# A change to a kernel

A Trainium2 kernel in raw Bass. Each change is traced through the code before it is run; then its result is given, and at the end why.

## The inputs

From the reference program:

~~~python
D_MODEL = 1024
BATCH = 1
SEQ = 256
DEPTH = 1
D_FF = 2816
HEAD_DIM = 64
NSA_HEADS = 8
NSA_KV_GROUPS = 2
NSA_HPG = NSA_HEADS // NSA_KV_GROUPS
CMP_BLOCK = 32
CMP_STRIDE = 16
CMP_HIDDEN = 256
SEL_BLOCK = 64
SEL_TOP_N = 16
SEL_Q_BLOCK = 64
WINDOW = 512
WIN_Q_BLOCK = 128
FOX_HEADS = 8
FOX_Q_BLOCK = 128
MEM_LEN = 256
MEM_HEADS = 4
MEM_HEAD_DIM = D_MODEL // MEM_HEADS
NUM_BUCKETS = 32
MAX_DISTANCE = 128
RMS_EPS = 1e-6
NEG_INF = -1e30
FORCE_BONUS = 1e4
NSA_Q = NSA_HEADS * HEAD_DIM
NSA_KV = NSA_KV_GROUPS * HEAD_DIM
FOX_W = FOX_HEADS * HEAD_DIM
IN_SPLITS = (NSA_Q, NSA_KV, NSA_KV, NSA_KV, NSA_KV, NSA_KV, NSA_KV, 3 * NSA_HEADS,
             FOX_W, FOX_W, FOX_W, FOX_HEADS, D_MODEL, D_MODEL)
IN_WIDTH = NSA_Q + 6 * NSA_KV + 3 * NSA_HEADS + 3 * FOX_W + FOX_HEADS + 2 * D_MODEL
DEPTH_2 = 2
N_A_LAYERS = DEPTH_2 // 2
N_B_LAYERS = DEPTH_2 - N_A_LAYERS
RWKV_HEADS = D_MODEL // HEAD_DIM
GN_EPS = 64e-5
N_Q_HEADS = D_MODEL // HEAD_DIM
N_KV_HEADS = 2
def setup_inputs(seed=0):
    out = dict(first_inputs(seed))
    for name, value in second_inputs(seed + 1).items():
        if name != "x":
            out[name + "_2"] = value
    return out
def setup_inputs(seed=0):
    import zlib
    import numpy as np
    out = dict(_drawn_inputs(seed))
    spreads = {}
    factors = {'ffn1_norm': 4.266,
     'mix_norm': 4.044,
     'cmp_pos_k': 4.257,
     'mem_q_norm': 8.0,
     'mem_kv_norm': 8.0,
     'ffn2_norm': 5.422,
     'ln_mix_2': 2.677,
     'a_w1_2': 8.0,
     'a_w2_2': 8.0,
     'a_gn_g_2': 5.337,
     'a_gn_b_2': 4.672,
     'kv_norm_2': 8.0,
     'k_gain_2': 8.0,
     'b_q_gain_2': 8.0,
     'b_sinks_2': 45.44}
    for name, (base, spread) in spreads.items():
        noise = np.random.default_rng([zlib.crc32(name.encode()), seed]).standard_normal(out[name].shape)
        drawn = base * np.exp(spread * noise) if base else spread * noise
        out[name] = __import__('jax').numpy.asarray(drawn.astype(out[name].dtype))
    for name, factor in factors.items():
        out[name] = (out[name] * factor).astype(out[name].dtype)
    return out
~~~

## The kernel

This version passes the check below. Parts that the changes do not touch are left out, as marked.

~~~python
from contextlib import ExitStack
import numpy as np
import concourse.bass as bass
from concourse import mybir
P = 128
SEQ = 256
TT = SEQ // P
D = 1024
KC = D // P
HD = 64
D_FF = 2816
D_FF2 = 4 * D
HEADS = 8
GROUPS = 2
HPG = HEADS // GROUPS
CMP_STRIDE, CMP_BLOCK = 16, 32
NCMP = SEQ // CMP_STRIDE - 1
# ... lines 18 to 20 left out
PAIRS = RH // 2
C = 32
NCH = SEQ // C
# ... lines 24 to 32 stand in the diff
ALU = mybir.AluOpType
ACT = mybir.ActivationFunctionType
AX = mybir.AxisListType.X
# ... lines 36 to 41 left out
FIRST = {}
# ... lines 43 to 46 left out
TILES = _at
RAW = [FIRST[name] + n for name, count in (("cmp", 4), ("lora", 2)) for n in range(count)]
CUT = [g for g in range(TILES) if g not in RAW]
# ... lines 50 to 62 left out
    out, at = {}, 0
# ... lines 64 to 72 left out
        self.handle, self.total, self.base = handle, 0, 0
    def one(self, n=1):
        self.total += n
        return self.handle, n
# ... lines 77 to 85 left out
class Chain:
    def __init__(self, eng, signal):
        self.eng, self.steps = eng, signal
    def done(self, ins):
        ins.then_inc(*self.steps.one())
        self.eng.wait_ge(self.steps.handle, self.steps.total)
def build(nc, a, out, stop=None):
    ctx = ExitStack()
    with ctx:
# ... lines 95 to 97 left out
        def sig(name):
            if name not in signals:
                signals[name] = Signal(ctx.enter_context(nc.semaphore(name)))
            return signals[name]
        def sb(stack, name, shape, dtype=F32):
            return stack.enter_context(nc.sbuf_tensor(name, shape, dtype))
        def pair(stack, name, shape):
            return tuple(sb(stack, f"{name}_{part}{nc.next_id()}", shape, F32R) for part in ("hi", "lo"))
        def stage():
            for s in signals.values():
                s.base = s.total
# ... lines 109 to 115 stand in the diff
        e.stat = sb(ctx, "stat", [P, 8])
        e.ps = ctx.enter_context(nc.psum_tensor("ps", [P, 8, 512], F32))
        e.loaded = [Signal(ctx.enter_context(nc.semaphore(f"tile_loaded{i}"))) for i in range(RING)]
        e.tile_hi = Signal(ctx.enter_context(nc.semaphore("tile_hi_ready")))
        e.tile_lo = Signal(ctx.enter_context(nc.semaphore("tile_lo_ready")))
        e.tile_done = Signal(ctx.enter_context(nc.semaphore("tile_done")))
        e.f_dram = nc.dram_tensor("f_dram", [8, 512], F32, kind="Internal").ap()
        e.n_dram = nc.dram_tensor("n_dram", [NCH, RH, C, C], F32, kind="Internal").ap()
        e.t_dram = nc.dram_tensor("t_dram", [NCH, RH, C, C], F32, kind="Internal").ap()
        stages = [
            ("load", lambda: load_stage(e)),
            ("ffn1", lambda: ffn_stage(e, "ffn1", "ffn1_norm", D_FF, True)),
            ("mixer", lambda: mixer_section(e, ctx, stop)),
# ... lines 129 to 147 left out
def place_in_cut(g):
    return g - sum(r < g for r in RAW)
def feed(e, sp, upto):
    last = min(TILES, upto + RING)
    while e.issued < last:
# ... lines 153 to 194 stand in the diff
def product(pe, out, left, right, start, stop):
    pe.matmul(out, left[0], right[0], start=start, stop=False)
    pe.matmul(out, left[0], right[1], start=False, stop=False)
    return pe.matmul(out, left[1], right[0], start=False, stop=stop)
def cut(pair, *index):
    return tuple(part[index] for part in pair)
ALL = slice(None)
# ... lines 202 to 228 stand in the diff
            xs = e.x[:, t, half * 512:(half + 1) * 512]
            if scale == 1.0:
                dve.tensor_tensor(xs, e.ps[:, bank0 + 2 * t + half, :], xs, ALU.add)
            else:
                dve.scalar_tensor_tensor(out=xs, in0=e.ps[:, bank0 + 2 * t + half, :], scalar=scale, in1=xs,
                                         op0=ALU.mult, op1=ALU.add)
def split_scaled(e, act, dve, factor, dst, tmp, whole=None):
    turned, scaled, headed = e.sig("x_turned"), e.sig("x_scaled"), e.sig("x_hi_ready")
    def place(n):
        t, half = n // 2, n % 2
        return ALL, slice(4 * half, 4 * half + 4), span(t, P)
    if act is not None:
        for n in range(4):
            act.wait_ge(*scaled.at(n + 1))
            act.activation(dst[0][place(n)], tmp[:, n], ACT.Copy).then_inc(*headed.one())
        return
    for n in range(5):
# ... lines 246 to 249 left out
        if n >= 1:
            dve.wait_ge(*headed.at(n))
            dve.tensor_tensor(dst[1][place(n - 1)], tmp[:, n - 1], dst[0][place(n - 1)].bitcast(F32), ALU.subtract)
def norm_stage(e, gain, src=None, dst=None, plain=False):
    e.stage()
    nc = e.nc
    src = e.x if src is None else src
# ... lines 257 to 260 left out
    with nc.Block() as block, ExitStack() as stack:
# ... lines 262 to 264 left out
        def _(act):
            for t in range(TT):
                act.activation(xn[:, t, :], src[:, t, :], ACT.Square,
# ... lines 268 to 274 stand in the diff
        def _(dve):
            link = Chain(dve, chain)
# ... lines 277 to 281 left out
            for t in range(TT):
                dve.tensor_scalar(xn[:, t, :], src[:, t, :], e.stat[:, 6 + t:7 + t], None,
                                  ALU.mult).then_inc(*normed.one())
            if plain:
                for n in range(4):
                    t, half = n // 2, n % 2
                    dve.wait_ge(*turned.at(n + 1))
                    dve.tensor_tensor(dst[:, 4 * half:4 * half + 4, span(t, P)],
# ... lines 290 to 296 stand in the diff
                t, half = n // 2, n % 2
                if half == 0:
                    pe.wait_ge(*normed.at(t + 1))
                for k in range(4):
                    tr = pe.transpose(e.ps[:, n, span(k, P)], xn[:, t, span(4 * half + k, P)], const(e, "ident"))
                tr.then_inc(*turned.one())
def ffn_stage(e, section, gain, width, gated):
    with ExitStack() as stack:
        hT = e.pair(stack, "hT", [P, KC, SEQ])
        norm_stage(e, gain, None, hT)
        ffn_products(e, section, hT, width, gated)
def ffn_products(e, section, hT, width, gated):
    e.stage()
    nc = e.nc
    steps = width // 256
    per = 3 if gated else 2
    g0 = FIRST[section]
    depth = 3
# ... lines 315 to 323 stand in the diff
        tmp = e.sb(stack, f"gate{nc.next_id()}", [P, 2, 2 * SEQ])
        def slot(part, j):
            at = 2 * (j % depth)
            return part[:, at:at + 2, :].rearrange("p m n -> p (m n)")
        @block.sync
        def _(sp):
            feed(e, sp, g0 + per * steps)
        @block.tensor
        def _(pe):
            def down(j):
                pe.wait_ge(*hidden_ready.at(j + 1))
                row_to_natural(e, pe, down_tile(j), hid, 2 * (j % depth), 4, j == 0, j == steps - 1)
            for j in range(steps):
                if j >= 2:
# ... lines 338 to 346 stand in the diff
                tile_after(e, act, up_tile(j, 0))
                if j >= 2:
# ... lines 349 to 351 left out
                heads_before(e, act, up_tile(j, per - 2) + 1)
                act.wait_ge(*whole_ready.at(j + 1))
# ... lines 354 to 361 stand in the diff
                if gated:
                    tile_after(e, dve, up_tile(j, 1))
                else:
# ... lines 365 to 371 stand in the diff
                dve.tensor_tensor(slot(hid[1], j), whole[:, j % 2, :], slot(hid[0], j).bitcast(F32),
# ... lines 373 to 380 stand in the diff
    nc = e.nc
    by = {"scalar": e.sig("act_evacuated"), "vector": e.sig("dve_evacuated")}
    counts, order = {"scalar": 0, "vector": 0}, []
    for job in jobs:
        counts[job[3]] += 1
        order.append(counts[job[3]])
    def evacuate_all(eng, kind):
# ... lines 388 to 394 stand in the diff
        def _(sp):
            feed(e, sp, jobs[-1][0] + 1)
        @block.tensor
        def _(pe):
            for n, (g, product, src, _, _) in enumerate(jobs):
                if n >= 8:
                    pe.wait_ge(*by[jobs[n - 8][3]].at(order[n - 8]))
                product(e, pe, g, src, n % 8)
# ... lines 403 to 408 left out
def out_stage(e, section, src):
    e.stage()
    g0 = FIRST[section]
# ... lines 412 to 482 left out
def attention_stage(e, units, fillers=(), hT=None, wide=False):
# ... lines 484 to 491 left out
    with nc.Block() as block, ExitStack() as stack:
# ... lines 493 to 540 left out
        def _(act):
            for step in range(n + 1):
# ... lines 543 to 551 left out
                if step < len(fillers):
                    g, dst = fillers[step]
                    tile_after(e, act, g)
                    act.activation(dst, e.ps[:, 7, :], ACT.Copy).then_inc(*filled.one())
                u = step - 1
                if u >= 0:
# ... lines 558 to 561 left out
                    src = e.ps[:, 4:6, :].rearrange("p b n -> p (b n)")[:, 0:width]
                    act.activation(pT[:, u % 2, 0:width], src, ACT.Copy).then_inc(*copied.one())
# ... lines 564 to 627 left out
        m.o_nsa = e.pair(stack, "o_nsa", [P, 4, SEQ])
        m.o_fox = e.pair(stack, "o_fox", [P, 4, SEQ])
# ... lines 630 to 648 left out
def bias_stage(e, m):
    e.stage()
    nc = e.nc
    loaded, stored, back, table_done, cmp_done, copied, flipped = (
        e.sig(x) for x in ("load0", "load1", "load2", "bias_row_ready", "cmp_bias_ready", "bias_row_copied",
                           "bias_flipped"))
    with nc.Block() as block, ExitStack() as stack:
# ... lines 656 to 661 left out
        def _(sp):
            sp.dma_start(buckets[:, :], e.a.buckets).then_inc(*loaded.one(16))
            sp.dma_start(table[:, :], e.a.table).then_inc(*loaded.one(16))
            sp.dma_start(flip[:, :], e.a.flip).then_inc(*loaded.one(16))
# ... lines 666 to 670 left out
        def _(pe):
            pe.wait_ge(*loaded.at(48))
# ... lines 673 to 695 left out
def mixer_projections(e, m):
    g = FIRST["mix"]
    flat = lambda v: v.rearrange("p m n -> p (m n)")
    def to_pairs(act, bank):
        for kind in range(2):
            for group in range(GROUPS):
                src = bank[group * HD:(group + 1) * HD, kind * SEQ:(kind + 1) * SEQ]
                act.activation(m.pairs_kv[kind][0:HD, group, :], src, ACT.Copy)
                last = act.activation(m.pairs_kv[kind][HD:P, group, 0:SEQ - 1], src[:, 1:SEQ], ACT.Copy)
# ... lines 705 to 772 left out
def compress_stage(e, m):
    e.stage()
    nc = e.nc
    g0 = FIRST["cmp"]
    NB = GROUPS * NCMP
# ... lines 778 to 781 left out
    with nc.Block() as block, ExitStack() as stack:
        blocks = [e.sb(stack, f"cmp_blocks{n}", [P, 16, GROUPS, NCMP]) for n in range(2)]
        hidden = [e.sb(stack, f"cmp_hidden{n}", [P, 2, NB]) for n in range(2)]
# ... lines 785 to 788 left out
        def _(sp):
            feed(e, sp, g0 + 4)
        @block.tensor
        def _(pe):
            for kind in range(2):
# ... lines 794 to 806 stand in the diff
                mm = pe.matmul(e.ps[0:HD, 4, 0:NB], w2k[:, mt, :], hidden[0][:, mt, :], start=(mt == 0), stop=(mt == 1))
            mm.then_inc(*kc_done.one())
            pe.wait_ge(*gelu_done.at(2))
            for g in range(GROUPS):
                for mt in range(2):
                    mm = pe.matmul(e.ps[0:NCMP, 5, g * HD:(g + 1) * HD], hidden[1][:, mt, g * NCMP:(g + 1) * NCMP],
                                   w2v[:, mt, :], start=(mt == 0), stop=(mt == 1))
# ... lines 814 to 829 left out
        def _(act):
            for kind in range(2):
                tile_after(e, act, g0 + 2 * kind + 1)
                act.activation(hidden[kind][:, :, :], e.ps[:, 2 * kind:2 * kind + 2, 0:NB],
                               ACT.Gelu_apprx_tanh).then_inc(*gelu_done.one())
            act.wait_ge(*sub_ready.at(1))
            act.activation(pc[:, :, :, :].rearrange("p t h c -> p (t h c)"),
                           pc[:, :, :, :].rearrange("p t h c -> p (t h c)"), ACT.Exp).then_inc(*exp_done.one())
            heads_before(e, act, g0 + 5)
        @block.vector
        def _(dve):
            link = Chain(dve, chain)
            for kind in range(2):
                pos = small(e, "pos_k" if kind == 0 else "pos_v")
                for half in range(2):
                    src = m.pairs_kv[kind][:, :, 16 * half:16 * half + 240].rearrange("p g (c s) -> p s g c", s=16)[:, 0:16:2]
                    x = dve.tensor_tensor(
                        blocks[kind][:, 8 * half:8 * half + 8], src,
# ... lines 848 to 851 left out
            dve.tensor_copy(kcT[HD:P, :], e.ps[0:HD, 4, NCMP:NB]).then_inc(*kc_copied.one())
# ... lines 853 to 865 left out
            dve.tensor_tensor(rows, rows, over(st[:, 0, :]), ALU.subtract).then_inc(*sub_ready.one())
# ... lines 867 to 873 left out
            link.done(x)
            dve.tensor_tensor(rows, rows, over(st[:, 3, :]), ALU.mult).then_inc(*weights_ready.one())
            dve.wait_ge(*turned.at(1))
            dve.tensor_copy(m.pcT[:, :, :].rearrange("p h n -> p (h n)"),
                            e.ps[0:NCMP, 0:4, :].rearrange("p b n -> p (b n)"))
            rests_before(e, dve, g0 + 5)
def nsa_unit(e, m, t, i):
    keys, cols = keys_of(t)
    def scores(pe, banks):
        for kind in range(2):
            for g in range(GROUPS):
                mm = pe.matmul(banks[g][:, kind, 0:keys], m.q[g * HD:(g + 1) * HD, i, t * P:(t + 1) * P],
                               m.ksw[g * HD:(g + 1) * HD, kind, 0:keys], start=True, stop=True)
# ... lines 887 to 892 left out
    def values(pe, pT, out):
        lasts = []
        for g in range(GROUPS):
            dst = out[g * HD:(g + 1) * HD, 0:P]
            for kind in range(2):
                for kb in range(t + 1):
                    at = kind * P + g * HD
                    pe.matmul(dst, m.vsw[:, kb, at:at + HD], pT[:, 2 * g + kind, kb, :],
                              start=(kind == 0 and kb == 0), stop=False)
            lasts.append(pe.matmul(dst, m.vc[:, g, :], m.pcT[:, g * HPG + i, t * P:(t + 1) * P],
# ... lines 903 to 908 left out
def fox_unit(e, m, t, j):
    keys, cols = keys_of(t)
    minus = const(e, "minus_head").rearrange("p (h n) -> p h n", h=HEADS)
    def scores(pe, banks):
        for cc in range(2):
            for par in range(2):
                pair = 2 * j + cc
# ... lines 916 to 940 left out
def up_stage(e, m):
    e.stage()
    nc = e.nc
    g0 = FIRST["up"]
    sig_done, y_done, headed, chain = (e.sig(x) for x in ("sigmoid_done", "y_done", "x_hi_ready", "dve_step"))
    flat = lambda v: v.rearrange("p m n -> p (m n)")
    with nc.Block() as block, ExitStack() as stack:
        part = e.sb(stack, "y_fox", [P, 2, 512])
        y = e.sb(stack, "y_whole", [P, 2, 512])
        @block.sync
        def _(sp):
            feed(e, sp, g0 + 4)
        @block.scalar
        def _(act):
            heads_before(e, act, g0 + 1)
# ... lines 956 to 959 left out
            for n in range(4):
                heads_before(e, act, g0 + n + 1)
                act.wait_ge(*y_done.at(n + 1))
                act.activation(flat(m.hT[0][:, 2 * n:2 * n + 2, :]), y[:, n % 2, :], ACT.Copy).then_inc(*headed.one())
        @block.tensor
        def _(pe):
# ... lines 966 to 978 stand in the diff
            def rest(n):
                dve.wait_ge(*headed.at(n + 1))
                dve.tensor_tensor(flat(m.hT[1][:, 2 * n:2 * n + 2, :]), y[:, n % 2, :],
                                  flat(m.hT[0][:, 2 * n:2 * n + 2, :]).bitcast(F32), ALU.subtract)
            for n in range(4):
                tile_after(e, dve, g0 + n)
# ... lines 985 to 988 left out
                link.done(dve.tensor_tensor(part[:, n % 2, :], e.ps[:, 2 * (n % 2) + 1, :],
                                            flat(m.ab[:, 8 + 2 * n:10 + 2 * n, :]), ALU.mult))
                dve.tensor_tensor(y[:, n % 2, :], y[:, n % 2, :], part[:, n % 2, :], ALU.add).then_inc(*y_done.one())
# ... lines 992 to 1012 left out
def load_mem_stage(e, mem):
    e.stage()
    loaded = e.sig("load0")
    with e.nc.Block() as block:
        @block.sync
        def _(sp):
            sp.dma_start(mem[:, :, :], e.a.mem.rearrange("(t p) d -> p t d", p=P)).then_inc(*loaded.one(16))
            sp.wait_ge(*loaded.at(16))
# ... lines 1021 to 1058 left out
        w.before, w.bT, w.kmT = big(stack, "before", "bT", "kmT")
# ... lines 1060 to 1076 left out
def rwkv_projections(e, w):
# ... lines 1078 to 1083 left out
    xs = [(w.gT, w.aT, w.ldT)[n % 3] for n in range(6)]
    first = [FIRST["r"], FIRST["k"], FIRST["v"]]
    g_lora = FIRST["lora"]
    flat = lambda v: v.rearrange("p m n -> p (m n)")
    with nc.Block() as block:
# ... lines 1089 to 1093 left out
        def _(dve):
            h, xx = w.h, w.xx
            def mix(n):
                for k in range(KC):
                    x = dve.scalar_tensor_tensor(out=xs[n][:, k, :], in0=xx[:, k, :], scalar=mu[:, n, k:k + 1],
                                                 in1=h[:, k, :], op0=ALU.mult, op1=ALU.add)
                x.then_inc(*xs_ready.one())
            def rest(n):
                dve.wait_ge(*headed.at(n + 1))
                dve.tensor_tensor(w.mixed[n % 2][1][:, :, :], xs[n][:, :, :],
                                  w.mixed[n % 2][0][:, :, :].bitcast(F32), ALU.subtract).then_inc(*split.one())
            dve.tensor_tensor(xx[:, :, 1:SEQ], h[:, :, 0:SEQ - 1], h[:, :, 1:SEQ], ALU.subtract)
# ... lines 1106 to 1109 left out
            for n in range(3):
                for i in range(4):
                    rests_before(e, dve, first[n] + i + 1)
                    if i == 0:
                        mix(n + 1)
                    if i == 2 and n < 2:
                        rest(n + 1)
            mix(4)
            mix(5)
            rests_before(e, dve, g_lora + 2)
            rests_before(e, dve, g_lora + 3)
        @block.tensor
        def _(pe):
            for n in range(3):
                pe.wait_ge(*split.at(n + 1))
                for i in range(4):
                    j = 4 * n + i
# ... lines 1127 to 1141 stand in the diff
            for k in range(KC):
# ... lines 1143 to 1151 stand in the diff
            for mt in range(KC):
                mm = pe.matmul(e.ps[:, mt // 2, (mt % 2) * SEQ:(mt % 2 + 1) * SEQ], l2[0:64, 0, mt * P:(mt + 1) * P],
                               w.hid[0:64, 0, :], start=True, stop=True)
            mm.then_inc(*lora_out.one())
            for mt in range(KC):
                mm = pe.matmul(e.ps[:, 4 + mt // 2, (mt % 2) * SEQ:(mt % 2 + 1) * SEQ], l2[64:P, 0, mt * P:(mt + 1) * P],
                               w.hid[64:P, 0, :], start=True, stop=True)
            mm.then_inc(*lora_out.one())
            pe.wait_ge(*lora_copied.at(1))
            for mt in range(KC):
# ... lines 1162 to 1174 stand in the diff
                for i in range(4):
# ... lines 1176 to 1182 stand in the diff
                    else:
                        x = act.activation(flat((w.rT, w.kT)[n][:, 2 * i:2 * i + 2, :]), bank, ACT.Copy)
                    x.then_inc(*evacuated.one())
            act.wait_ge(*lora_in.at(1))
            act.activation(w.hid[0:64, 0, :], e.ps[0:64, 4, 0:SEQ], ACT.Tanh).then_inc(*lora_hidden.one())
            act.wait_ge(*lora_in.at(2))
# ... lines 1189 to 1195 stand in the diff
                for mt in range(KC):
# ... lines 1197 to 1203 stand in the diff
            heads_before(e, act, g_lora + 3)
def rwkv_prepare(e, w):
    e.stage()
    nc = e.nc
    (cum_ready, prev_ready, exps, kk_ready, squared, sums_done, clamped, root, inv_ready, spread, rk_ready,
     bonus_done, chain) = (e.sig(x) for x in (
# ... lines 1210 to 1213 left out
    before, cum, ep, em = w.before, w.cum, w.ep, w.em
# ... lines 1215 to 1221 left out
    with nc.Block() as block, ExitStack() as stack:
        inv = e.sb(stack, "kk_inverse", [RH, 2, SEQ])
        @block.vector
        def _(dve):
# ... lines 1226 to 1242 left out
            dve.tensor_tensor(all2(before), all2(cum), all2(w.ldT), ALU.subtract).then_inc(*prev_ready.one())
# ... lines 1244 to 1259 left out
        def _(act):
# ... lines 1261 to 1268 left out
            act.activation(all2(before), all2(before), ACT.Exp).then_inc(*exps.one())
# ... lines 1270 to 1301 left out
def rwkv_grams(e, w):
# ... lines 1303 to 1309 left out
    with nc.Block() as block:
        @block.tensor
        def _(pe):
# ... lines 1313 to 1323 left out
            for n in range(8):
                src = (w.bT, w.kmT)[n // 4]
                t, half = (n % 4) // 2, n % 2
                pe.wait_ge(*read.at(n + 1))
                bank = 4 + n if n < 4 else n - 4
# ... lines 1329 to 1355 left out
def rwkv_inverse(e, w):
    e.stage()
    v = rwkv_views(w)
    loaded, solved, stored, back, chain = (e.sig(x) for x in ("load0", "inverse_ready", "load1", "load2", "dve_step"))
    with e.nc.Block() as block:
        @block.sync
        def _(sp):
            sp.dma_start(v.n.rearrange("p j i -> p (j i)"), e.n_dram.rearrange("c h j i -> (c h) (j i)")).then_inc(*loaded.one(16))
# ... lines 1364 to 1372 left out
        def _(dve):
# ... lines 1374 to 1377 left out
            dve.wait_ge(*loaded.at(16))
# ... lines 1379 to 1386 left out
def rwkv_chunks(e, w):
# ... lines 1388 to 1390 left out
    z_ready, z_done, chain, loaded = (e.sig(x) for x in ("state_ready", "state_done", "dve_step", "load0"))
# ... lines 1392 to 1400 left out
    def copy_out(eng, copy, par, ch):
        b, rows = place(ch)
        eng.wait_ge(*w_done[par].at(ch + 1))
        copy(rhs[rows, par, :], e.ps[rows, par, :]).then_inc(*w_copied[par].one())
        eng.wait_ge(*u_done[par].at(ch + 1))
        if ch >= 1:
            eng.wait_ge(*y_done[par].at(ch))
        copy(u[rows, par, :], e.ps[rows, 2 + par, :]).then_inc(*u_copied[par].one())
    def copy_y(eng, copy, par, ch):
        eng.wait_ge(*y_done[par].at(ch + 1))
        copy(y[:, ch // 4, par], e.ps[:, 6 + par, :].rearrange("p (a d) -> p a d", d=HD)).then_inc(*y_copied[par].one())
    with e.nc.Block() as block, ExitStack() as stack:
        zsum = e.sb(stack, "state_sum", [P, PAIRS, HD])
        @block.sync
        def _(sp):
            lo, hi = ROWS_AT["gn_g"][0], ROWS_AT["gn_b"][1]
            sp.dma_start(w.before[:, :, :].rearrange("p m n -> p (m n)"), e.a.rows[:, lo:hi]).then_inc(*loaded.one(16))
            sp.wait_ge(*loaded.at(16))
# ... lines 1419 to 1482 left out
def rwkv_group_norm(e, w, dst):
# ... lines 1484 to 1492 left out
    with e.nc.Block() as block, ExitStack() as stack:
# ... lines 1494 to 1498 left out
        def _(dve):
# ... lines 1500 to 1503 left out
            dve.tensor_tensor(y, y, over(1), ALU.subtract).then_inc(*centred.one())
# ... lines 1505 to 1534 left out
def swa_section(e, stop):
    nc = e.nc
    with ExitStack() as stack:
# ... lines 1538 to 1541 left out
        s.o, kvT, hT = (e.pair(stack, name, [P, KC, SEQ]) for name in ("o_swa", "kvT", "hT"))
        norm_stage(e, "kv_norm", None, kvT)
        norm_stage(e, "ln_mix1", None, hT)
        swa_projections(e, s, kvT, hT)
        attention_stage(e, [swa_unit(e, s, t, j) for t in range(TT) for j in range(4)])
        out_stage(e, "wo2", s.o)
def swa_projections(e, s, kvT, hT):
    e.stage()
    g_kv, g_q = FIRST["kv"], FIRST["wq"]
# ... lines 1551 to 1556 left out
    with e.nc.Block() as block, ExitStack() as stack:
# ... lines 1558 to 1560 left out
        def _(sp):
            sp.dma_start(s.sinks[:, :], e.a.rows[:, slice(*ROWS_AT["sinks"])]).then_inc(*sinks_loaded.one(16))
            feed(e, sp, g_q + 4)
# ... lines 1564 to 1575 stand in the diff
                col_to_T(e, pe, g_q + n, hT, 1 + n)
            pe.wait_ge(*squared.at(1))
            pe.matmul(e.ps[0:RH, 7, 0:SEQ], head_sum[:, 0, :], sq[:, PAIRS, :], start=True, stop=True)
            for pair in range(PAIRS):
                if pair % 2 == 0:
                    pe.wait_ge(*squared.at(pair // 2 + 2))
                mm = pe.matmul(e.ps[0:RH, 6, 0:SEQ], head_sum[:, pair, :], sq[:, pair, :], start=(pair == 0), stop=(pair == PAIRS - 1))
# ... lines 1583 to 1585 left out
            for n in range(PAIRS + 1):
                which = 1 if n == PAIRS else 0
                mm = pe.matmul(e.ps[:, n // 2, n % 2 * SEQ:(n % 2 + 1) * SEQ], head_back[0:RH, n % PAIRS, :],
                               inv[:, 2, which, :], start=True, stop=True)
# ... lines 1590 to 1592 left out
        def _(act):
            tile_after(e, act, g_kv)
            act.activation(s.q[:, PAIRS, :], e.ps[:, 0, 0:SEQ], ACT.Copy).then_inc(*raw.one())
            act.activation(sq[:, PAIRS, :], e.ps[:, 0, 0:SEQ], ACT.Square).then_inc(*squared.one())
            act.activation(s.v[:, :, :], e.ps[:, 5, 0:SEQ].rearrange("p (t n) -> p t n", t=TT), ACT.Copy).then_inc(*raw.one())
            for n in range(4):
                tile_after(e, act, g_q + n)
                act.activation(flat(s.q[:, 2 * n:2 * n + 2, :]), e.ps[:, 1 + n, :], ACT.Copy).then_inc(*raw.one())
# ... lines 1601 to 1622 left out
def swa_unit(e, s, t, j):
# ... lines 1624 to 1638 left out
    def values(pe, pT, out):
        lasts = []
        for g in range(2):
# ... lines 1642 to 1645 left out
            lasts.append(mm)
        return lasts
    def store(link, out):
        return store_pair(link, cut(s.o, ALL, span(j, 2), span(t, P)), out.rearrange("p (c n) -> p c n", c=2))
    sink = s.sinks[:, :].rearrange("p (g c) -> p g c", g=2)[:, :, 2 * j:2 * j + 2]
# ... lines 1651 to 1657 stand in the diff
def column(v):
    return np.asarray(v).reshape(-1, P).T
# ... lines 1660 to 1664 left out
    half = n_heads // 2
    return np.concatenate([np.arange(h * HD, (h + 1) * HD) for i in range(half) for h in (i, i + half)])
def lay_out_stream(i):
    tiles = []
    def ffn(ups, down):
# ... lines 1670 to 1678 stand in the diff
    w_in = i["mix_w_in"][0]
    at, start = {}, 0
# ... lines 1681 to 1683 left out
        at[name] = np.arange(start, start + width)
# ... lines 1685 to 1688 left out
        for half in range(2):
# ... lines 1690 to 1692 left out
    tiles.extend(row_tiles(i["mix_w_out"][0]))
    cols(i["mem_w_kv"][0])
    cols(i["mem_w_q"][0])
    tiles.extend(row_tiles(i["mem_w_o"][0]))
# ... lines 1697 to 1736 left out
    for pair in range(PAIRS):
        for half in range(2):
# ... lines 1739 to 1786 left out
~~~

## The check

Each version is built for the chip and then run in the instruction-level simulator with its race detector on. The run must end, and the outputs must be finite and agree with the reference within bounds. A version can fail by a data race, a semaphore race, a deadlock, NaN or inf, wrong values, a read of memory that it has not written, or a refusal by the build. The simulator fills memory that was never written with NaN and refuses most reads of bytes that still belong to an earlier tile.

## Change 1, to the kernel above

~~~diff
--- before.py
+++ after.py
@@ -24,9 +24,11 @@
 RMS_EPS = 1e-6
 GN_EPS = 64e-5
 NEG = -1e30
+LAG = 2
 RING = 4
-SPLIT = 2
+SPLIT = 4
 TILE = 2048
+HALF = TILE // 2
 WIN = 128
 F32 = mybir.dt.float32
 F32R = mybir.dt.float32r
@@ -109,7 +111,7 @@
         e.sig, e.sb, e.stage, e.pair = sig, sb, stage, pair
         e.ring = sb(ctx, "ring", [P, RING, TILE])
         e.x = sb(ctx, "x_sb", [P, TT, D])
-        e.w_hi, e.w_lo = pair(ctx, "tile", [P, SPLIT, TILE])
+        e.w_hi, e.w_lo = pair(ctx, "tile", [P, SPLIT, HALF])
         e.hi_issued = e.lo_issued = 0
         e.const = sb(ctx, "const_sb", [P, CONST_N])
         e.small = sb(ctx, "small_sb", [P, SMALL_N])
@@ -153,42 +155,51 @@
         g = e.issued
         former = g - RING
         if former in RAW:
-            sp.wait_ge(e.tile_done.handle, former + 1)
+            multiplied(e, sp, former)
         elif former >= 0:
-            sp.wait_ge(e.tile_lo.handle, place_in_cut(former) + 1)
+            sp.wait_ge(e.tile_lo.handle, 2 * place_in_cut(former) + 2)
         sp.dma_start(e.ring[:, g % RING, :], e.a.stream[g]).then_inc(e.loaded[g % RING].handle, 16)
         e.issued += 1
+def multiplied(e, eng, g, half=1):
+    eng.wait_ge(e.tile_done.handle, 2 * g + half + 1)
 def may_split(n, g):
-    return n < len(CUT) and (n < SPLIT or CUT[n - SPLIT] <= g - 2) and (
-        CUT[n] - RING not in RAW or CUT[n] - RING <= g - 2)
+    if n >= 2 * len(CUT):
+        return False
+    tile, before = CUT[n // 2], n - SPLIT
+    return (before < 0 or 2 * CUT[before // 2] + before % 2 <= 2 * (g - 1)) and (
+        tile - RING not in RAW or tile - RING <= g - 2)
 def heads_before(e, act, g):
     while may_split(e.hi_issued, g):
         n = e.hi_issued
-        tile = CUT[n]
-        act.wait_ge(e.loaded[tile % RING].handle, 16 * (tile // RING + 1))
-        if n >= SPLIT:
-            act.wait_ge(e.tile_done.handle, CUT[n - SPLIT] + 1)
-        act.activation(e.w_hi[:, n % SPLIT, :], e.ring[:, tile % RING, :], ACT.Copy).then_inc(e.tile_hi.handle, 1)
+        tile, before = CUT[n // 2], n - SPLIT
+        if n % 2 == 0:
+            act.wait_ge(e.loaded[tile % RING].handle, 16 * (tile // RING + 1))
+        if before >= 0:
+            multiplied(e, act, CUT[before // 2], before % 2)
+        act.activation(e.w_hi[:, n % SPLIT, :], e.ring[:, tile % RING, span(n % 2, HALF)],
+                       ACT.Copy).then_inc(e.tile_hi.handle, 1)
         e.hi_issued += 1
 def rests_before(e, dve, g):
     while may_split(e.lo_issued, g):
         n = e.lo_issued
         dve.wait_ge(e.tile_hi.handle, n + 1)
-        dve.tensor_tensor(e.w_lo[:, n % SPLIT, :], e.ring[:, CUT[n] % RING, :], e.w_hi[:, n % SPLIT, :].bitcast(F32),
-                          ALU.subtract).then_inc(e.tile_lo.handle, 1)
+        dve.tensor_tensor(e.w_lo[:, n % SPLIT, :], e.ring[:, CUT[n // 2] % RING, span(n % 2, HALF)],
+                          e.w_hi[:, n % SPLIT, :].bitcast(F32), ALU.subtract).then_inc(e.tile_lo.handle, 1)
         e.lo_issued += 1
 def split_before(e, eng, g):
     (heads_before if eng is e.nc.scalar else rests_before)(e, eng, g)
 def tile_after(e, eng, g):
     split_before(e, eng, g + 1)
-    eng.wait_ge(e.tile_done.handle, g + 1)
-def arrived(e, pe, g, **dims):
-    n = place_in_cut(g)
+    multiplied(e, eng, g)
+def arrived(e, pe, g, half):
+    n = 2 * place_in_cut(g) + half
     pe.wait_ge(e.tile_lo.handle, n + 1)
-    return tuple(w[:, n % SPLIT, :].rearrange("p (k n) -> p k n", **dims) for w in (e.w_hi, e.w_lo))
-def arrived_raw(e, pe, g, k):
+    return e.w_hi[:, n % SPLIT, :], e.w_lo[:, n % SPLIT, :]
+def chunks_of(pair):
+    return tuple(part.rearrange("p (k n) -> p k n", k=KC) for part in pair)
+def arrived_raw(e, pe, g):
     pe.wait_ge(e.loaded[g % RING].handle, 16 * (g // RING + 1))
-    return e.ring[:, g % RING, :].rearrange("p (k n) -> p k n", k=k)
+    return e.ring[:, g % RING, :]
 def store_pair(link, dst, src):
     link.done(link.eng.tensor_copy(dst[0], src))
     return link.eng.tensor_tensor(dst[1], src, dst[0].bitcast(F32), ALU.subtract)
@@ -202,27 +213,29 @@
 def span(n, width):
     return slice(n * width, (n + 1) * width)
 def col_to_T(e, pe, g, src, bank):
-    w = arrived(e, pe, g, k=KC)
     for m in range(2):
+        w = chunks_of(arrived(e, pe, g, m))
         for k in range(KC):
-            mm = product(pe, e.ps[:, bank, span(m, SEQ)], cut(w, ALL, k, span(m, P)), cut(src, ALL, k, ALL),
+            mm = product(pe, e.ps[:, bank, span(m, SEQ)], cut(w, ALL, k, ALL), cut(src, ALL, k, ALL),
                          k == 0, k == KC - 1)
-    mm.then_inc(*e.tile_done.one())
+        mm.then_inc(*e.tile_done.one())
 def col_to_natural(e, pe, g, src, bank):
-    w = arrived(e, pe, g, k=KC)
+    arrived(e, pe, g, 1)
+    n = 2 * place_in_cut(g) % SPLIT
+    w = tuple(part[:, n:n + 2, :].rearrange("p m (k n) -> p m k n", k=KC) for part in (e.w_hi, e.w_lo))
     for t in range(TT):
         for k in range(KC):
-            mm = product(pe, e.ps[:, bank, span(t, 256)], cut(src, ALL, k, span(t, P)), cut(w, ALL, k, ALL),
-                         k == 0, k == KC - 1)
-    mm.then_inc(*e.tile_done.one())
+            mm = product(pe, e.ps[:, bank, span(t, 256)].rearrange("p (m n) -> p m n", m=2),
+                         cut(src, ALL, k, span(t, P)), cut(w, ALL, ALL, k, ALL), k == 0, k == KC - 1)
+    mm.then_inc(*e.tile_done.one(2))
 def row_to_natural(e, pe, g, src, k0, bank0, first, last):
-    w = arrived(e, pe, g, k=2)
     for k in range(2):
+        w = arrived(e, pe, g, k)
         for t in range(TT):
             for half in range(2):
                 mm = product(pe, e.ps[:, bank0 + 2 * t + half, :], cut(src, ALL, k0 + k, span(t, P)),
-                             cut(w, ALL, k, span(half, 512)), first and k == 0, last and k == 1)
-    mm.then_inc(*e.tile_done.one())
+                             cut(w, ALL, span(half, 512)), first and k == 0, last and k == 1)
+        mm.then_inc(*e.tile_done.one())
 def add_residual(e, dve, bank0, scale):
     for t in range(TT):
         for half in range(2):
@@ -268,7 +281,7 @@
                                accum_out=e.stat[:, t:t + 1]).then_inc(*squares.one())
             act.wait_ge(*mean.at(1))
             act.activation(e.stat[:, 4:6], e.stat[:, 2:4], ACT.Sqrt).then_inc(*root.one())
-            heads_before(e, act, e.tile_done.total + 1)
+            heads_before(e, act, e.tile_done.total // 2 + 1)
             if not plain:
                 split_scaled(e, act, None, factor, dst, tmp)
         @block.vector
@@ -290,7 +303,7 @@
                                       e.ps[:, n, :].rearrange("p (k n) -> p k n", k=4), factor(half, t), ALU.mult)
             else:
                 split_scaled(e, None, dve, factor, dst, tmp)
-            rests_before(e, dve, e.tile_done.total + 1)
+            rests_before(e, dve, e.tile_done.total // 2 + 1)
         @block.tensor
         def _(pe):
             for n in range(4):
@@ -315,9 +328,9 @@
     act_done, whole_ready, hi_ready, hidden_ready = (
         e.sig(x) for x in ("gate_ready", "hidden_whole_ready", "hidden_hi_ready", "hidden_ready"))
     def up_tile(j, which):
-        return g0 + (0 if j == 0 else per - 1 + per * (j - 1)) + which
+        return g0 + (per - 1) * j + max(j - LAG, 0) + which
     def down_tile(j):
-        return g0 + (per * steps - 1 if j == steps - 1 else (per - 1) * 2 + per * j)
+        return g0 + (per - 1) * min(j + LAG + 1, steps) + j
     with nc.Block() as block, ExitStack() as stack:
         hid = e.pair(stack, "hidden", [P, depth * 2, SEQ])
         whole = e.sb(stack, f"hidden_whole{nc.next_id()}", [P, 2, 2 * SEQ])
@@ -338,9 +351,10 @@
                     pe.wait_ge(*hidden_ready.at(j - 1))
                 for which in range(per - 1):
                     col_to_T(e, pe, up_tile(j, which), hT, 2 * (j % 2) + which)
-                if j >= 1:
-                    down(j - 1)
-            down(steps - 1)
+                if j >= LAG:
+                    down(j - LAG)
+            for j in range(steps - LAG, steps):
+                down(j)
         @block.scalar
         def _(act):
             for j in range(steps):
@@ -354,8 +368,8 @@
                 act.activation(slot(hid[0], j), whole[:, j % 2, :], ACT.Copy).then_inc(*hi_ready.one())
                 if j + 1 < steps:
                     heads_before(e, act, up_tile(j + 1, 0))
-            heads_before(e, act, down_tile(steps - 1))
-            heads_before(e, act, down_tile(steps - 1) + 1)
+            for j in range(steps - LAG, steps):
+                heads_before(e, act, down_tile(j) + 1)
         @block.vector
         def _(dve):
             for j in range(steps):
@@ -365,7 +379,7 @@
                     rests_before(e, dve, up_tile(j, 0) + 1)
                 dve.wait_ge(*act_done.at(j + 1))
                 if j >= depth:
-                    dve.wait_ge(e.tile_done.handle, down_tile(j - depth) + 1)
+                    multiplied(e, dve, down_tile(j - depth))
                 dve.tensor_tensor(whole[:, j % 2, :], e.ps[:, 2 * (j % 2) + 1, :] if gated else tmp[:, j % 2, :],
                                   tmp[:, j % 2, :], ALU.mult).then_inc(*whole_ready.one())
                 dve.wait_ge(*hi_ready.at(j + 1))
@@ -373,8 +387,8 @@
                                   ALU.subtract).then_inc(*hidden_ready.one())
                 if j + 1 < steps:
                     rests_before(e, dve, up_tile(j + 1, 0))
-            rests_before(e, dve, down_tile(steps - 1))
-            tile_after(e, dve, down_tile(steps - 1))
+            for j in range(steps - LAG, steps):
+                tile_after(e, dve, down_tile(j))
             add_residual(e, dve, 4, 0.5 if gated else 1.0)
 def project_stage(e, jobs, extra=None):
     e.stage()
@@ -388,7 +402,7 @@
         for n, (g, _, _, who, evacuate) in enumerate(jobs):
             split_before(e, eng, g + 1)
             if who == kind:
-                eng.wait_ge(e.tile_done.handle, g + 1)
+                multiplied(e, eng, g)
                 evacuate(eng, e.ps[:, n % 8, :]).then_inc(*by[kind].one())
     with nc.Block() as block:
         @block.sync
@@ -794,13 +808,13 @@
                 pe.wait_ge(*blocks_ready.at(kind + 1))
                 for half in range(2):
                     g = g0 + 2 * kind + half
-                    w = arrived_raw(e, pe, g, KC)
+                    w = arrived_raw(e, pe, g).rearrange("p (m k n) -> p m k n", m=2, k=KC)
                     for mt in range(2):
                         for k in range(KC):
-                            mm = pe.matmul(e.ps[:, 2 * kind + mt, 0:NB], w[:, k, mt * P:(mt + 1) * P],
+                            mm = pe.matmul(e.ps[:, 2 * kind + mt, 0:NB], w[:, mt, k, :],
                                            blocks[kind][:, 8 * half + k].rearrange("p g c -> p (g c)"),
                                            start=(half == 0 and k == 0), stop=(half == 1 and k == KC - 1))
-                    mm.then_inc(*e.tile_done.one())
+                    mm.then_inc(*e.tile_done.one(2))
             pe.wait_ge(*gelu_done.at(1))
             w2k, w2v = (small(e, f"cmp_{x}_w2").rearrange("p (k n) -> p k n", k=2) for x in "kv")
             for mt in range(2):
@@ -966,13 +980,13 @@
             for n in range(4):
                 if n >= 2:
                     pe.wait_ge(*y_done.at(n - 1))
-                w = arrived(e, pe, g0 + n, k=KC)
-                for which, src in enumerate((m.o_nsa, m.o_fox)):
-                    for mt in range(2):
+                for mt in range(2):
+                    w = chunks_of(arrived(e, pe, g0 + n, mt))
+                    for which, src in enumerate((m.o_nsa, m.o_fox)):
                         for k in range(4):
                             mm = product(pe, e.ps[:, 2 * (n % 2) + which, span(mt, SEQ)],
-                                         cut(w, ALL, 4 * which + k, span(mt, P)), cut(src, ALL, k, ALL), k == 0, k == 3)
-                mm.then_inc(*e.tile_done.one())
+                                         cut(w, ALL, 4 * which + k, ALL), cut(src, ALL, k, ALL), k == 0, k == 3)
+                    mm.then_inc(*e.tile_done.one())
         @block.vector
         def _(dve):
             link = Chain(dve, chain)
@@ -1127,15 +1141,15 @@
                     if j >= 8:
                         pe.wait_ge(*evacuated.at(j - 7))
                     (col_to_natural if n == 2 else col_to_T)(e, pe, first[n] + i, w.mixed[n % 2], j % 8)
-            l1 = arrived_raw(e, pe, g_lora, KC)
+            l1 = arrived_raw(e, pe, g_lora).rearrange("p (m k n) -> p m k n", m=2, k=KC)
             pe.wait_ge(*evacuated.at(8))
             pe.wait_ge(*xs_ready.at(4))
             for k in range(KC):
-                mm = pe.matmul(e.ps[0:64, 4, 0:SEQ], l1[:, k, 0:64], xs[3][:, k, :], start=(k == 0), stop=(k == KC - 1))
+                mm = pe.matmul(e.ps[0:64, 4, 0:SEQ], l1[:, 0, k, 0:64], xs[3][:, k, :], start=(k == 0), stop=(k == KC - 1))
             mm.then_inc(*lora_in.one())
             pe.wait_ge(*xs_ready.at(5))
             for k in range(KC):
-                mm = pe.matmul(e.ps[64:P, 5, 0:SEQ], l1[:, k, 64:P], xs[4][:, k, :], start=(k == 0), stop=(k == KC - 1))
+                mm = pe.matmul(e.ps[64:P, 5, 0:SEQ], l1[:, 0, k, 64:P], xs[4][:, k, :], start=(k == 0), stop=(k == KC - 1))
             mm.then_inc(*lora_in.one())
             pe.wait_ge(*xs_ready.at(6))
             tail = small(e, "g1_tail").rearrange("p (k n) -> p k n", k=KC)
@@ -1143,9 +1157,9 @@
                 mm = pe.matmul(e.ps[0:32, 7, 0:SEQ], tail[:, k, :], xs[5][:, k, :], start=(k == 0), stop=(k == KC - 1))
             mm.then_inc(*lora_in.one())
             for k in range(KC):
-                mm = pe.matmul(e.ps[:, 6, 0:SEQ], l1[:, k, P:2 * P], xs[5][:, k, :], start=(k == 0), stop=(k == KC - 1))
-            mm.then_inc(*e.tile_done.one())
-            l2 = arrived_raw(e, pe, g_lora + 1, 2)
+                mm = pe.matmul(e.ps[:, 6, 0:SEQ], l1[:, 1, k, :], xs[5][:, k, :], start=(k == 0), stop=(k == KC - 1))
+            mm.then_inc(*e.tile_done.one(2))
+            l2 = arrived_raw(e, pe, g_lora + 1).rearrange("p (k n) -> p k n", k=2)
             pe.wait_ge(*evacuated.at(12))
             pe.wait_ge(*lora_hidden.at(4))
             pe.wait_ge(*tail_loaded.at(16))
@@ -1162,13 +1176,13 @@
                 dst = e.ps[:, mt // 2, (mt % 2) * SEQ:(mt % 2 + 1) * SEQ]
                 pe.matmul(dst, w.g2_tail[:, mt * P:(mt + 1) * P], w.hid[0:32, 2, :], start=True, stop=False)
                 mm = pe.matmul(dst, l2[:, 1, mt * P:(mt + 1) * P], w.hid[:, 1, :], start=False, stop=True)
-            mm.then_inc(*e.tile_done.one())
+            mm.then_inc(*e.tile_done.one(2))
         @block.scalar
         def _(act):
             def head(n):
                 act.wait_ge(*xs_ready.at(n + 1))
                 if n == 2:
-                    act.wait_ge(e.tile_done.handle, first[0] + 4)
+                    multiplied(e, act, first[0] + 3)
                 act.activation(w.mixed[n % 2][0][:, :, :], xs[n][:, :, :], ACT.Copy).then_inc(*headed.one())
             head(0)
             for n in range(3):
@@ -1176,7 +1190,7 @@
                     heads_before(e, act, first[n] + i + 1)
                     if i == 1 and n < 2:
                         head(n + 1)
-                    act.wait_ge(e.tile_done.handle, first[n] + i + 1)
+                    multiplied(e, act, first[n] + i)
                     bank = e.ps[:, (4 * n + i) % 8, :]
                     if n == 2:
                         x = act.activation(w.v[:, :, i * 256:(i + 1) * 256], bank.rearrange("p (t n) -> p t n", t=TT), ACT.Copy)
@@ -1189,7 +1203,7 @@
             act.activation(w.hid[64:P, 0, :], e.ps[64:P, 5, 0:SEQ], ACT.Copy).then_inc(*lora_hidden.one())
             act.wait_ge(*lora_in.at(3))
             act.activation(w.hid[0:32, 2, :], e.ps[0:32, 7, 0:SEQ], ACT.Sigmoid).then_inc(*lora_hidden.one())
-            act.wait_ge(e.tile_done.handle, g_lora + 1)
+            multiplied(e, act, g_lora)
             act.activation(w.hid[:, 1, :], e.ps[:, 6, 0:SEQ], ACT.Sigmoid).then_inc(*lora_hidden.one())
             for n, (dst, bias) in enumerate(((w.ldT, "w0"), (w.aT, "a0"))):
                 act.wait_ge(*lora_out.at(n + 1))
@@ -1197,7 +1211,7 @@
                     x = act.activation(dst[:, mt, :], e.ps[:, 4 * n + mt // 2, (mt % 2) * SEQ:(mt % 2 + 1) * SEQ],
                                        ACT.Sigmoid, bias=small(e, bias)[:, mt:mt + 1])
                 x.then_inc(*lora_copied.one())
-            act.wait_ge(e.tile_done.handle, g_lora + 2)
+            multiplied(e, act, g_lora + 1)
             for b in range(4):
                 act.activation(flat(w.gT[:, 2 * b:2 * b + 2, :]), e.ps[:, b, :], ACT.Copy)
             heads_before(e, act, g_lora + 2)
@@ -1564,12 +1578,14 @@
             sp.wait_ge(*sinks_loaded.at(16))
         @block.tensor
         def _(pe):
-            w = arrived(e, pe, g_kv, k=KC)
+            w = chunks_of(arrived(e, pe, g_kv, 0))
             for k in range(KC):
-                product(pe, e.ps[:, 0, 0:SEQ], cut(w, ALL, k, span(0, P)), cut(kvT, ALL, k, ALL), k == 0, k == KC - 1)
+                mm = product(pe, e.ps[:, 0, 0:SEQ], cut(w, ALL, k, ALL), cut(kvT, ALL, k, ALL), k == 0, k == KC - 1)
+            mm.then_inc(*e.tile_done.one())
+            w = chunks_of(arrived(e, pe, g_kv, 1))
             for t in range(TT):
                 for k in range(KC):
-                    mm = product(pe, e.ps[:, 5, span(t, P)], cut(kvT, ALL, k, span(t, P)), cut(w, ALL, k, span(1, P)),
+                    mm = product(pe, e.ps[:, 5, span(t, P)], cut(kvT, ALL, k, span(t, P)), cut(w, ALL, k, ALL),
                                  k == 0, k == KC - 1)
             mm.then_inc(*e.tile_done.one())
             for n in range(4):
@@ -1651,7 +1667,7 @@
     return Unit(keys=keys, scores=scores, combine=combine, values=values, store=store, sink=sink, gate=None)
 def col_tiles(w, columns):
     for at in range(0, len(columns), 256):
-        yield w[:, columns[at:at + 256]].reshape(KC, P, 256).transpose(1, 0, 2).reshape(P, TILE)
+        yield w[:, columns[at:at + 256]].reshape(KC, P, 2, P).transpose(1, 2, 0, 3).reshape(P, TILE)
 def row_tiles(w):
     for at in range(0, w.shape[0], 256):
         yield w[at:at + 256].reshape(2, P, D).transpose(1, 0, 2).reshape(P, TILE)
@@ -1670,9 +1686,9 @@
         ups, downs = [list(col_tiles(w, np.arange(w.shape[1]))) for w in ups], list(row_tiles(down))
         for j in range(len(downs)):
             tiles.extend(u[j] for u in ups)
-            if j:
-                tiles.append(downs[j - 1])
-        tiles.append(downs[-1])
+            if j >= LAG:
+                tiles.append(downs[j - LAG])
+        tiles.extend(downs[-LAG:])
     def cols(w, columns=None):
         tiles.extend(col_tiles(w, np.arange(w.shape[1]) if columns is None else columns))
     ffn([i["ffn1_w_gate"][0], i["ffn1_w_up"][0]], i["ffn1_w_down"][0])
~~~

### Trace

1. Hunks, in order.
 - Constants: `LAG = 2`, `SPLIT = 4`, `HALF = 1024`.
 - `pair(ctx, "tile", [P, SPLIT, HALF])`: `w_hi`, `w_lo` as four half-tile slots.
 - Ring helpers: `feed`, `multiplied`, `may_split`, `heads_before`, `rests_before`, `arrived`, `chunks_of`, `arrived_raw`; semaphores `tile_hi`, `tile_lo`, `tile_done` now count halves.
 - `col_to_T`, `col_to_natural`, `row_to_natural`: product loops and `tile_done` increments.
 - `norm_stage`: `e.tile_done.total // 2 + 1`, once on act and once on dve.
 - `ffn_products`: tile indices, down products lagging by two, tail loops.
 - `project_stage`, `compress_stage`, `up_stage`, the rwkv and swa projections: waits, views, increments of 1 or 2.
 - Host side: `col_tiles` and the ffn tile order.

2. Space. Old pair: 2 x 2 x 2048 x 4 = 32768 bytes per partition. New: 2 x 4 x 1024 x 4 = 32768. No growth.

3. Do the counts agree? `col_to_T` and `row_to_natural` increment once per half, `col_to_natural` and the raw tiles with `one(2)`, so each tile adds 2. `multiplied` waits for `2 * g + half + 1`; after tile 0 the count is 2, matching half=1. `feed` waits `tile_lo` for `2 * place_in_cut(former) + 2`, both halves. TensorE matmuls complete in program order per the Trainium skill's TensorE page, so an increment on the last matmul of a half covers that half.

4. Layout. `col_tiles` reshapes to (KC, P, 2, 128) and transposes to (P, 2, KC, 128); half m holds columns m*128..., and `chunks_of` reads k x 128 inside it. The raw views `"p (m k n)"` with m=2 match: `l1[:, 0, k, 0:64]`, `l1[:, 0, k, 64:P]` and `l1[:, 1, k, :]` are the old 0:64, 64:128 and 128:256. `row_tiles` is (k, 1024), so half k is row block k. `col_to_natural` takes slots n:n+2 with n = 0 or 2, inside four slots; its output is viewed as 2 x 128, 256 fp32 inside one bank.

5. Do the FFN indices match the stream? Gated, steps=11. Stream: u0 at 0,1; u1 at 2,3; u2 at 4,5; d0 at 6; u3 at 7,8; d1 at 9. `up_tile(2,0)` = 4, `up_tile(3,0)` = 6+1 = 7. `down_tile(0)` = 2*3+0 = 6, `down_tile(1)` = 8+1 = 9, `down_tile(8)` = 22+8 = 30, `down_tile(10)` = 32. `up_tile(10,0)` = 20+8 = 28. All 33 tiles are covered once. With depth 3, hidden j overwrites j-3 after `multiplied(e, dve, down_tile(j - depth))`; PE runs down(j-3) in its trip j-1, before up j. Closed.

6. What does `may_split` now allow? Old: `CUT[n - SPLIT] <= g - 2`, so `heads_before(g)` waited only for tiles up to g-2. New: `2 * CUT[before // 2] + before % 2 <= 2 * (g - 1)`. The last half of tile g-2 is 2g-3; the limit 2g-2 also admits half 0 of tile g-1. So `heads_before(g)` now waits, on act, for the first half of tile g-1. Every caller must therefore be at a point where PE can reach that half without later work from act.

7. `tile_after(g)` calls `split_before(g + 1)`, waiting for half 0 of g, then for all of g: safe wherever the tile wait itself was. In the FFN trip j=2, `heads_before(up_tile(3, 0))` has g=7 and waits for half 0 of tile 6, d0; that needs hidden 0 only, already produced. In the tail, `heads_before(down_tile(9) + 1)` = g 32 waits for half 0 of tile 31, down(9), whose hidden 9 is complete before act reaches that tail. `up_stage`'s opening `heads_before(e, act, g0 + 1)` waits for half 0 of g0, which PE multiplies without a `y_done` wait. These close.

8. What about `norm_stage`? It passes `e.tile_done.total // 2 + 1`, read while the code is traced. Let G be the number of tiles already multiplied; the argument is G+1. By step 6 the wait reaches half 0 of tile G, the next tile, which no product in the norm block has touched. The old call `total + 1` = G+1 reached only tile G-1, already done.

9. Run for the first norm, ffn1. The stages are load, then ffn1, and `norm_stage(e, gain, None, hT)` precedes `ffn_products`. The host emits ffn1 first, with 33 tiles; the raw tiles belong to "cmp" and "lora", so CUT begins 0, 1, 2. No tile product precedes: total is 0, g = 1.
 - n=0..3: before = -4..-1, allowed by `before < 0`; tiles 0 and 1 go into the four slots.
 - n=4: before = 0, tile = CUT[2] = 2. Test: 2*0 + 0 <= 2*(1-1) is 0 <= 0, true; 2 - RING = -2 is not in RAW. Act emits `multiplied(e, act, 0, 0)`, i.e. wait `tile_done >= 1`.
 - n=5: before = 1; 1 <= 0 is false; the loop ends.
 If the unseen load lines had already issued n=0..3, n=4 would still come here; issued earlier, it would carry the same wait earlier.

10. Can anything raise `tile_done` to 1? The norm PE function increments `turned` and no tile semaphore in its printed transpose loop. The first increment is half 0 of tile 0 in `ffn_products`. Is the block boundary needed to conclude? Suppose PE could run on into that block: `col_to_T` calls `arrived`, which waits `tile_lo >= 1`. The lo parts come from dve's `rests_before`, placed after `split_scaled(e, None, dve, ...)`. There dve runs `dve.wait_ge(*headed.at(n))` for n=1. `headed` is incremented only by act's `split_scaled`, which the code places after `heads_before`. So act waits for PE, PE for dve, dve for act. The cycle closes without any assumption about Block.

11. Could lo work issued earlier break it? The load stage's body is left out; if it had produced tile 0's lo parts, PE would still need `hT`, written by the same blocked `split_scaled`, and the printed FFN loop puts no wait on `headed` before its first product, so the stages rely on the block boundary. Act would still be stuck inside the norm block. The dve call in the same stage has the same bound and would wait for hi number 5, behind the same act wait.

12. Remaining places. `up_stage` now runs mt outside `which`: the two groups of one mt lie in different banks, and in each bank mt=0 finishes before mt=1 starts, so no open partial sum is cleared. swa: the kv halves increment once each, using banks 0 and 5. `heads_before` waits for the load only at even n, and the odd half follows on the same queue. No fault here.

13. Weighing. Layout, counts and space hold. The widened bound in `may_split` does not fit `norm_stage`'s argument, and the first norm stage meets it on every schedule: act waits for `tile_done >= 1` ahead of the work that would lead to that increment. Forecast: a deadlock in the ffn1 norm, before any output.

Verdict before the run: it deadlocks (chance of passing: 3 in 100).

### Result

The version deadlocked.

~~~text
DeadlockException: Deadlock detected!
simulate(): machine quiescent with 21 timeline(s) still parked — deadlock:
  core 0 I-118: parked on SemWait { wait: SyncWait { sync_type: semaphore, id: 117, ant_name: Some("x_hi_ready"), wait_mode: sem_ge_imm, wait_value: Some(1), wait_reg: None }, receive_overhead_ns: 7 }
  core 0 I-165: parked on SemWait { wait: SyncWait { sync_type: semaphore, id: 97, ant_name: Some("barrier_Pool_Activation_PE_DVE_SP_release"), wait_mode: sem_ge_imm, wait_value: Some(1), wait_reg: None }, receive_overhead_ns: 12 }
[cut]
~~~

## Trying a fix

Steps 6 to 10 found it: `x_hi_ready` at 1 (I-118) is dve's `headed.at(1)`; I-165 waits for a barrier release; the rest is cut. Compress's `g0 + 5` and lora's `g_lora + 3` make the same slip, so the bound in `may_split` is mended for every caller.

~~~diff
--- before.py
+++ after.py
@@ -167,5 +167,5 @@
         return False
     tile, before = CUT[n // 2], n - SPLIT
-    return (before < 0 or 2 * CUT[before // 2] + before % 2 <= 2 * (g - 1)) and (
+    return (before < 0 or 2 * CUT[before // 2] + before % 2 < 2 * (g - 1)) and (
         tile - RING not in RAW or tile - RING <= g - 2)
 def heads_before(e, act, g):
~~~

Strictly below `2 * (g - 1)` admits both halves of tile g-2 and none of g-1, the old reach in tiles. At g = 1, n=4 gives 0 < 0, so act goes on to `split_scaled`. Half slots and `LAG` remain. The risk is a half split too late for the new FFN order; its indices at 11 and 16 steps still close. A layout fault in left-out host lines could have been hidden. Passing is likely. Chance of passing: 86 in 100.

The patched version passed the check.

The run confirms that the strict bound ends the hang; the patched version was not run on a chip. The patch cures the fault and keeps the half slots and `LAG`. It gives up admitting work behind half 0 of tile g-1 at callers where that wait was safe. Exact bounds at the norm, compress and lora calls would keep it if no caller in the left-out lines overreaches too.

## Why change 1 failed

The rule, that a wait must not precede work on which its own increment depends, comes from the code. Before the change `CUT[n - SPLIT] <= g - 2` protected the norm, compress and lora calls: there it reached only tiles already multiplied. A chip would hang too: the Trainium skill's hang-debugging page lists unsatisfiable semaphore waits as a cause.

The trace in hindsight. Steps 6, 8, 9 and 10 decided it. Step 10 is false in one word: "`headed` is incremented only by act's `split_scaled`". `up_stage` also increments `x_hi_ready`, though later, so the cycle stands. Step 10's last sentence is also too strong: step 11 concedes that, had the left-out load stage made tile 0's lo parts, the hang would rest on the block boundary. Step 6 set a test for "Every caller", but steps 7 and 12 leave out the tails `heads_before(e, act, g0 + 5)` and `heads_before(e, act, g_lora + 3)`, which overreach in the same way; the patched version mends both through the bound in `may_split`. Step 9 takes the tile order from the host code, since the lines that fill `FIRST` are left out. Whatever the load stage issued, the result shows that the norm hangs, as step 11 held.

To carry over. When a change makes a completion count finer, recompute the last part that each prefetch bound admits, and check every caller for a wait whose increment depends on work that the wait itself holds back, in the same stage or a later one.
